# A change to a kernel

A Trainium2 kernel in Tile. Each change is traced through the code before it is run; then its result is given, and at the end why.

## The inputs

From the reference program:

~~~python
D_MODEL = 1024
BATCH = 1
SEQ = 256
DEPTH = 2
HEAD_DIM = 64
NSA_Q_HEADS = 8
NSA_KV_HEADS = 2
NSA_GROUP = NSA_Q_HEADS // NSA_KV_HEADS
NSA_WIDTH = NSA_Q_HEADS * HEAD_DIM
CMP_LEN = 32
CMP_STRIDE = 16
CMP_HIDDEN = 256
SEL_LEN = 64
SEL_TOPK = 16
WINDOW = 512
NSA_Q_BLOCK = 64
ROPE_THETA = 10000.0
HALF_DIM = HEAD_DIM // 2
FORCED_SCORE = 1e9
NEG_INF = -1e30
CONV_WIDTH = 256
CONV_LEN = 31
S5_WIDTH = 256
S5_GROUP_CH = 16
S5_GROUPS = S5_WIDTH // S5_GROUP_CH
S5_STATE = 64
DT_MIN = 1e-3
DT_MAX = 1e-1
MIX_WIDTH = NSA_WIDTH + CONV_WIDTH + S5_WIDTH
KV_WIDTH = 6 * NSA_KV_HEADS * HEAD_DIM
GATE_WIDTH = 3 * NSA_Q_HEADS
IN_WIDTH = NSA_WIDTH + KV_WIDTH + GATE_WIDTH + 2 * CONV_WIDTH + S5_WIDTH
SPLIT_POINTS = (NSA_WIDTH,
                NSA_WIDTH + KV_WIDTH,
                NSA_WIDTH + KV_WIDTH + GATE_WIDTH,
                NSA_WIDTH + KV_WIDTH + GATE_WIDTH + 2 * CONV_WIDTH)
D_FF = 2816
N_EXPERTS = 8
TOP_K = 2
D_FF_EXPERT = 3584
N_MOE = DEPTH // 2
~~~

The reference program's inputs, by name, type and shape:

~~~text
x: float32 [1, 256, 1024]
p: float32 [2, 1, 256, 256]
positions: int32 [1, 256]
w_in: float32 [2, 1024, 2072]
w_out: float32 [2, 1024, 1024]
cmp_pe: float32 [2, 2, 32, 64]
cmp_w1: float32 [2, 2, 2048, 256]
cmp_b1: float32 [2, 2, 256]
cmp_w2: float32 [2, 2, 256, 64]
cmp_b2: float32 [2, 2, 64]
conv_w: float32 [2, 31, 256]
conv_b: float32 [2, 256]
conv_ln_g: float32 [2, 256]
conv_ln_b: float32 [2, 256]
s5_a_re: float32 [2, 16, 64]
s5_a_im: float32 [2, 16, 64]
s5_log_dt: float32 [2, 16]
s5_b_re: float32 [2, 16, 64, 16]
s5_b_im: float32 [2, 16, 64, 16]
s5_c_re: float32 [2, 16, 16, 64]
s5_c_im: float32 [2, 16, 16, 64]
s5_d: float32 [2, 256]
s5_glu_w: float32 [2, 256, 256]
s5_glu_b: float32 [2, 256]
ffn_w1: float32 [1, 1024, 2816]
ffn_w3: float32 [1, 1024, 2816]
ffn_w2: float32 [1, 2816, 1024]
moe_router: float32 [1, 1024, 8]
moe_w1: float32 [1, 8, 1024, 3584]
moe_w3: float32 [1, 8, 1024, 3584]
moe_w2: float32 [1, 8, 3584, 1024]
ple_gate_w: float32 [2, 1024, 1024]
ple_gate_b: float32 [2, 1024]
ple_proj: float32 [2, 256, 1024]
ln_g: float32 [2, 3, 1024]
ln_b: float32 [2, 3, 1024]
~~~

## The kernel

This version passes the check below. Parts that the changes do not touch are left out, as marked.

~~~python
import math
from contextlib import ExitStack, contextmanager
import concourse.bass as bass
import concourse.tile as tile
from concourse import mybir
F32 = mybir.dt.float32
F32R = mybir.dt.float32r
I32 = mybir.dt.int32
U32 = mybir.dt.uint32
AF = mybir.ActivationFunctionType
ALU = mybir.AluOpType
AX = mybir.AxisListType
P = 128
D = 1024
S = 256
TT = S // P
KT = D // P
DEPTH = 2
IN_W = 2072
D_FF = 2816
D_FFE = 3584
NE = 8
ALPHA = (2 * DEPTH) ** 0.25
LN_EPS = 1e-5
NEG = -1e30
NB = 15
_C = {}
# ... lines 28 to 32 left out
C_TOT = _cw
_L = {}
# ... lines 35 to 40 left out
L_TOT = _lw + (_lw % 2)
# ... lines 42 to 56 left out
def square_consts():
    import numpy as np
    r = np.arange(P)
    c = (np.eye(P), np.where(r[None, :] <= r[:, None], 0.0, NEG), (r[:, None] < r[None, :]) * 1.0, np.ones((P, P)), np.broadcast_to(r, (P, P)))
    return np.concatenate(c, 1).astype(np.float32)
# ... lines 62 to 91 left out
def tap_table(w):
    import numpy as np
    t = np.zeros((DEPTH, TP, CG, NG, NI, CG), np.float32)
    v = np.concatenate([w, np.zeros((DEPTH, 1, NG * CG), np.float32)], 1).reshape(DEPTH, NI, TP, NG, CG)
    for c in range(CG):
        t[:, :, c, :, :, c] = v[..., c].transpose(0, 2, 3, 1)
    return t.reshape(DEPTH, P, NG * NI * CG)
# ... lines 99 to 118 left out
PI_MAX = 3.1415925
LATER = ("oh", "ol", "kr", "cy", "uz", "u5")
TORD = (1, 0)
ORDER = (4, 5, 0, 1, 2, 3, 6, 7)
SEQ = ("ascawcswwwwacwcwasasssaavsaswwwaaa", "accawwswcscawwsawsasasvsawaaswawaw")
POOLW = (0, 2, 4, 6)
POOLN = ((6, 7, 8, 9), (4, 9, 10, 11))
POOLA = ((4,), (0, 1, 2, 3, 4))
RB = 4
EARLY = 8
RBN = 2
OV = 2
HB = 4
GRP = 2
SM = 64
OVF = 1
BK = 33
KCV = (1, 2)
GH = 3
RH = 7
PJ = 8
KL = 4
GK = (9,)
GT = ("tr", "tr", "one", "one")
GT0 = ("o", "y", "bu", "s")
CHUNKS = ((0, 1024), (1024, 1024), (2048, 1024), (3072, 512))
TP, CG, NG, NI = 4, 32, 8, 8
UW = S + TP * (NI - 1)
HALVES = [slice(0, 512), slice(512, 1024)]
THIRDS = [slice(0, 512), slice(512, 768), slice(768, 1024)]
RG = (0, 0)
RW = (0, 0)
PG = (HALVES, THIRDS)
PW = (HALVES, THIRDS)
class Trunk:
    def __init__(self, ctx, tc, a, out):
        self.tc, self.nc, self.a, self.out = tc, tc.nc, a, out
        pool = lambda name, bufs, **k: ctx.enter_context(tc.tile_pool(name=name, bufs=bufs, **k))
        self.cp = pool("cp", 1)
        self.st = pool("st", 1)
        self.xp = pool("xp", 1)
        self.new_xT()
        self.sm = pool("sm", 2)
        self.ring, self.nload = [(self.st, "raw", RB)] * RB, 0
        self.pre = []
        self.todo = []
        self.late = []
    @contextmanager
    def after(self, *insts):
        with ExitStack() as st:
            for i in insts:
                st.enter_context(self.tc.issue_after(i.ins))
            yield
    @contextmanager
    def psum(self, name, **tags):
        with self.tc.tile_pool(name=name, bufs=1, space=bass.MemoryType.PSUM) as ps:
            old = getattr(self, "ps", None)
            self.ps = (ps, tags)
            yield
            self.ps = old
    def bank(self, tag, name, banks=1):
        ps, tags = self.ps
        if tag == "one":
            turn = [t for t, n in tags.items() if t != "tr" for _ in range(n)]
            tag = turn[self.turn % len(turn)]
            self.turn += 1
        return ps.tile([P, 512 * banks], F32, tag=tag, name=name, bufs=tags[tag])
    def acc(self, name="acc"):
        return self.bank("acc", name, 2).rearrange("p (a b) -> p a b", a=2)
    def tr(self, name="tr"):
        return self.bank("tr", name)
    def pair(self, name, tag="one"):
        return [self.bank(tag, name) for _ in range(2)]
    def C(self, n, w, off=0):
        return self.c[:, _C[n] + off : _C[n] + off + w]
    def load(self, src, a, b):
        v = self.room(F32, "wraw")[:, : a * b].rearrange("p (a b) -> p a b", a=a)
        self.loaded = self.nc.sync.dma_start(v, src)
        return v
    def room(self, dt, name):
        pool, tag, n = self.ring[self.nload % len(self.ring)]
        self.nload += 1
        return pool.tile([P, 2048], dt, tag=tag, name=name, bufs=n)
    def turned(self, *less):
        n = self.nload % len(self.ring)
        return [r for r in self.ring[n:] + self.ring[:n] if r[:2] not in less]
    def parts(self, raw, a, b, low=None):
        nc = self.nc
        step = max(1, 1024 // b)
        for i0 in range(0, a, step):
# ... lines 209 to 211 left out
            both = self.st.tile([P, 2, 1024], F32R, tag="hl", name="whl", bufs=HB)
# ... lines 213 to 217 left out
    def stream(self, src, a, b):
        yield from self.parts(self.pre.pop(0) if self.pre else self.load(src, a, b), a, b)
    def lazy(self, src, a, b, k0):
        box = []
        def raw():
            if not box:
                box.append(self.load(src, a, b))
            return box[0]
        step = max(1, 1024 // b)
        def piece(i0):
            got = []
            def get():
                if not got:
                    m = min(step, a - i0)
                    got.extend((k0 + i0 + i, h, l) for i, h, l in self.parts(raw()[:, i0 : i0 + m], m, b))
                return got
            return get
        return [piece(i0) for i0 in range(0, a, step)]
    def mm3(self, dst, xh, xl, wh, wl, start, stop):
        mm = self.nc.tensor.matmul
        mm(dst, xh, wh, start=start, stop=False)
        mm(dst, xl, wh, start=False, stop=False)
        return mm(dst, xh, wl, start=False, stop=stop)
    def split(self, dh, dl, src, low=None):
        h = self.hi = self.nc.scalar.activation(dh, src, AF.Copy)
        return h, (low or self.nc.vector).tensor_tensor(dl, src, dh.bitcast(F32), op=ALU.subtract)
    def split_scaled(self, hi, lo, t, f):
        self.nc.scalar.activation(hi, t, AF.Copy, scale=f)
        self.nc.vector.scalar_tensor_tensor(lo, t, f, hi.bitcast(F32), op0=ALU.mult, op1=ALU.subtract)
        return [(hi[:, i], lo[:, i]) for i in range(2)]
    def new_whole_xT(self):
        self.xh, self.xl = self.cp.tile([P, KT, S], F32, tag="xh", name="xw"), None
    def new_xT(self, dt=F32R):
        self.xh, self.xl = (self.cp.tile([P, KT, S], dt, tag=n, name=n) for n in ("xh", "xl"))
# ... lines 252 to 255 left out
        ps = self.tr("xtr")
# ... lines 257 to 264 left out
    def gelu(self, t, u):
        nc = self.nc
        nc.scalar.activation(t, u, AF.Square, scale=math.sqrt(0.044715))
        nc.vector.scalar_tensor_tensor(t, t, 1.0, u, op0=ALU.add, op1=ALU.mult)
        nc.scalar.activation(t, t, AF.Tanh, scale=math.sqrt(2.0 / math.pi))
    def range_reduce(self, ang, sc, ni, nf):
        nc = self.nc
        nc.vector.tensor_scalar(ni, ang, INV_2PI, None, op0=ALU.mult)
        nc.vector.tensor_copy(nf, ni)
        r = sc[:, 0]
        nc.vector.scalar_tensor_tensor(r, nf, -PI_C1, ang, op0=ALU.mult, op1=ALU.add)
        nc.vector.scalar_tensor_tensor(r, nf, -PI_C2, r, op0=ALU.mult, op1=ALU.add)
        nc.vector.scalar_tensor_tensor(r, nf, -PI_C3, r, op0=ALU.mult, op1=ALU.add)
        nc.vector.tensor_scalar(nf, r, math.pi / 2, -2 * math.pi, op0=ALU.is_gt, op1=ALU.mult)
        nc.vector.scalar_tensor_tensor(sc[:, 1], r, math.pi / 2, nf, op0=ALU.add, op1=ALU.add)
        nc.vector.tensor_scalar(sc, sc, PI_MAX, -PI_MAX, op0=ALU.min, op1=ALU.max)
    def setup(self):
# ... lines 282 to 284 left out
        xT = self.st.tile([P, 2048], F32, tag="raw", name="wraw", bufs=RB).rearrange("p (k t) -> p k t", k=KT)
# ... lines 286 to 290 left out
        self.c = self.s5p.tile([P, C_TOT], F32, name="c")
        nc.sync.dma_start(self.c, a["consts"])
        sq = self.lp.tile([P, 2, D], F32, tag="lnp", name="sq", bufs=1).rearrange("p a d -> p (a d)")[:, : 5 * P]
        nc.sync.dma_start(sq, a["squares"])
        self.pos = cp.tile([P, TT], I32, name="pos")
# ... lines 296 to 299 left out
        self.eps = cp.tile([P, 1], F32, name="eps")
        nc.vector.memset(self.eps, LN_EPS)
        sqr = cp.tile([P, 5, P], F32R, name="sqr")
        nc.gpsimd.tensor_copy(sqr.rearrange("p a b -> p (a b)"), sq)
        self.identr, self.causr, self.trir, self.onesr = (sqr[:, i] for i in range(4))
        self.ident, self.one, self.slot = (sqr[:, i].bitcast(F32) for i in (0, 3, 4))
        self.kTz = cp.tile([P, 2, 2, S], F32, tag="kTz", name="kTz")
        self.kbz = self.s5p.tile([P, 2, 16], F32, name="kbz")
        self.rcos = self.s5p.tile([P, TT, 64], F32, name="rcos")
        self.rsin = self.s5p.tile([P, TT, 64], F32, name="rsin")
    def load_x(self):
        self.x = self.xp.tile([P, TT, D], F32, tag="x", name="x")
        self.nc.sync.dma_start(self.x, self.a["x"][0].rearrange("(t p) d -> p t d", p=P))
    def layer_params(self, l, queue):
        pk = self.s5p.tile([P, L_TOT], F32, tag="pk", name="pk")
        queue.dma_start(pk, self.a["params"][l])
        self.col = lambda n, w=1, off=0: pk[:, _L[n] + off : _L[n] + off + w]
        self.nc.vector.tensor_scalar(self.col("s5_glu_b", 2), self.col("s5_glu_b", 2), 0.5, None, op0=ALU.mult)
    def layer_tables(self, scr, rope):
        nc, col = self.nc, self.col
        at = 0
        def T(w=8):
            nonlocal at
            at += w
            return scr[:, at - w : at]
        two = lambda t: t.rearrange("p (k n) -> p k n", k=2)
        are, aim = col("are", 8), col("aim", 8)
        mag = self.s5p.tile([P, 8], F32, tag="mag", name="mag")
# ... lines 328 to 348 left out
        ps, spare = two(T(512)), T(512)
# ... lines 350 to 378 left out
        E = self.ep.tile([P, 2, 8, 256], F32, tag="E", name="E")
        tmp = spare.rearrange("p (j u b) -> p j u b", j=2, u=16)
        CT = self.s5p.tile([P, 3, 8, 32], F32, tag="CT", name="CT")
# ... lines 382 to 410 left out
    def ln_params(self, l, i, pool=None, tag="lnp", queue=None):
        t = (pool or self.lp).tile([P, 2, D], F32, tag=tag, name="lnp", bufs=1)
        (queue or self.nc.gpsimd).dma_start(t.rearrange("p a d -> p (a d)"), self.a["lnp"][l, i : i + 1, :].to_broadcast([P, 2 * D]))
        return t
    def layer_norm(self, r, fill, lnp, out, done, pieces=HALVES):
        nc, sm = self.nc, self.sm
        cols = HALVES
        st = sm.tile([P, 3, 6], F32, tag="bst", name="bst")[:, : len(pieces)]
# ... lines 419 to 423 left out
        mv = sm.tile([P, 2], F32, tag="mv", name="mv")
        nc.vector.bn_aggr(mv, st)
        rs = sm.tile([P, 1], F32, tag="rs", name="rs")
# ... lines 427 to 436 left out
    def residual(self, acc, x):
        return lambda c: self.nc.vector.scalar_tensor_tensor(x[:, c], x[:, c], ALPHA, at(acc, c), op0=ALU.mult, op1=ALU.add)
    def square_parts(self, order, raw, low):
        nc = self.nc
        out = {}
        for n, k in enumerate(order):
            if n % 2 == 0:
                both = self.st.tile([P, 2, D], F32R, tag="hl", name="whi", bufs=HB)
# ... lines 445 to 450 left out
            yield out
    def square(self, acc, lh, ll, parts, order, bias=None, pieces=HALVES, rows=KT // 2):
        first = order[:rows]
        seq = [(k, c) for k in first for c in pieces] + [(k, c) for c in pieces for k in order[rows:]]
# ... lines 455 to 464 left out
    def mixer(self, l, mp):
# ... lines 466 to 468 left out
        tk = lambda tt: slice(tt * P, (tt + 1) * P)
        mm = nc.tensor.matmul
        flat = mp.tile([P, 2, 16, 2, 16], F32, tag="flat", name="flat")
        upad = mp.tile([P, 2, UW + TP], F32, tag="upad", name="upad")
# ... lines 473 to 478 left out
        def kv_columns():
            kv = [self.acc(f"kv{tt}") for tt in range(TT)]
            def mms(tt, k, wh, wl):
                for h, (c0, c1) in enumerate(((0, 512), (512, 792))):
                    m = self.mm3(kv[tt][:, h, : c1 - c0], xh[:, k, tk(tt)], xl[:, k, tk(tt)], wh[:, c0:c1], wl[:, c0:c1], k == 0, k == 7)
                return m
            held = []
            for ku in range(4):
                if ku == 2:
                    yield kv
                for kk, wh, wl in self.stream(w[:, 2 * ku : 2 * ku + 2, 512:1304], 2, 792):
# ... lines 490 to 492 left out
                    if late:
                        held.append((k, wh, wl))
                        if k < HB - 1:
                            continue
# ... lines 497 to 499 left out
                    else:
                        mms(1, k, wh, wl)
                    if cv is not None:
                        advance(cv, KCV[l])
            yield kv
        cv = None
        kvs = kv_columns()
        if l:
            next(kvs)
        za = [self.tr(f"z{i}") for i in range(3)]
        for ku in range(4):
            for kk, wh, wl in self.stream(w[:, 2 * ku : 2 * ku + 2, 1304:2072], 2, 768):
# ... lines 512 to 519 left out
        sg = mp.tile([P, 2, S], F32, tag="csg", name="csg")
        nc.scalar.activation(sg, z2[1], AF.Tanh, scale=0.5)
        nc.vector.scalar_tensor_tensor(upad[:, :, 30 : 30 + S], sg, 1.0, z2[0], op0=ALU.add, op1=ALU.mult)
        u5 = mp.tile([P, 2, S], F32, tag="u5", name="u5")
        nc.vector.tensor_copy(u5, z2[2])
        if l == 0:
            scr = self.xp.tile([P, 2048], F32, tag="pp", name="scr")
            with self.tc.issue_after(self.first[0].ins), self.tc.issue_after(self.first[1].ins):
                tables = self.layer_tables(scr, True)
            advance(tables)
        mix = [None] * KT
        cy = mp.tile([P, 2, S], F32, tag="cy", name="cy")
        cv = self.conv_taps(l, mp, upad, cy)
        s5 = self.s5_layer(l, mp, u5, mix)
        for kv in kvs:
            pass
        kr = mp.tile([P, TT, 3, P], F32, tag="kr", name="kr")
        vv = mp.tile([P, TT, 3, P], F32, tag="vv", name="vv")
        gt = mp.tile([P, TT, 24], F32, tag="gt", name="gt")
        def rope(dst, src, tt, nb, nh):
            n = nb * nh
            m1 = mp.tile([P, 8, 64], F32, tag="s5t1", name="rm1", bufs=2)
            m2 = mp.tile([P, 8, 64], F32, tag="s5t2", name="rm2", bufs=2)
            M1 = m1[:, :n].rearrange("p (b h) d -> p b h d", b=nb)
            M2 = m2[:, :n].rearrange("p (b h) d -> p b h d", b=nb)
            cb = self.rcos[:, tt].unsqueeze(1).unsqueeze(1)
            sb = self.rsin[:, tt].unsqueeze(1).unsqueeze(1)
            nc.vector.tensor_mul(M1, src, cb.to_broadcast([P, nb, nh, 64]))
            nc.vector.tensor_mul(M2[:, :, :, 32:64], src[:, :, :, 0:32], sb[:, :, :, 0:32].to_broadcast([P, nb, nh, 32]))
            nc.vector.tensor_mul(M2[:, :, :, 0:32], src[:, :, :, 32:64], sb[:, :, :, 32:64].to_broadcast([P, nb, nh, 32]))
            return nc.vector.tensor_add(dst, M1, M2)
        for tt in range(TT):
            f = kv[tt].rearrange("p a (b e) -> p (a b) e", e=256)[:, 0:3]
            hd = lambda t: t.rearrange("p b (h d) -> p b h d", h=2)
            nc.scalar.activation(vv[:, tt], f[:, :, P:], AF.Copy)
            nc.scalar.activation(gt[:, tt], kv[tt][:, 1, 256:280], AF.Tanh, scale=0.5)
            rope(hd(kr[:, tt]), hd(f[:, :, 0:P]), tt, 3, 2)
        nc.vector.tensor_scalar(gt, gt, 0.5, 0.5, op0=ALU.mult, op1=ALU.add)
        cmp = self.compress(l, mp, flat, kr, vv, gt, lambda: qT)
        qa = [self.tr(f"qa{tt}") for tt in range(TT)]
        for ku in range(2):
            for kk, wh, wl in self.stream(w[:, 4 * ku : 4 * ku + 4, 0:512], 4, 512):
                k = 4 * ku + kk
                for tt in range(TT):
                    qlast = self.mm3(qa[tt], xh[:, k, tk(tt)], xl[:, k, tk(tt)], wh, wl, k == 0, k == 7)
            if ku == 0:
                advance(cmp, 1)
        advance(cv)
        advance(cmp, 1)
        qT = mp.tile([P, 4, S], F32, tag="qT", name="qT")
        for tt in range(TT):
            qr = mp.tile([P, 4, 2, 64], F32, tag="pT", name="qr", bufs=2)
            rlast = rope(qr.rearrange("p g v d -> p v g d"), qa[tt].rearrange("p (v g d) -> p v g d", v=2, g=4), tt, 2, 4)
            ps = self.tr("qTp")
            for g in range(4):
                nc.tensor.transpose(ps[:, g * P : (g + 1) * P], qr[:, g].rearrange("p v d -> p (v d)"), self.ident)
            qcopy = nc.scalar.activation(qT[:, :, tk(tt)], ps.rearrange("p (g t) -> p g t", g=4), AF.Copy, scale=0.125)
        ps = self.tr("kTp")
        for b in range(2):
            for tt in range(TT):
                nc.tensor.transpose(ps[:, (b * 2 + tt) * P : (b * 2 + tt + 1) * P], kr[:, tt, 1 + b], self.ident)
        p3 = ps.rearrange("p (b t) -> p b t", b=2)
        nc.scalar.activation(self.kTz[0:64, :, 0], p3[0:64], AF.Copy)
        nc.scalar.activation(self.kTz[64:128, :, 1], p3[64:128], AF.Copy)
        self.order = [qlast.ins, rlast.ins, qcopy]
        def rest():
            if l == 0:
                with self.after(self.loaded):
                    self.load_x()
                    lnp = self.ln_params(l, 0, queue=nc.sync)
            wo = a["w_out"][l].rearrange("(k p) f -> p k f", p=P)
            raws, lows = {}, {}
            def raw(k):
                u = k // 2
                if u not in raws:
                    raws[u] = self.load(wo[:, 2 * u : 2 * u + 2], 2, D)
                return raws[u][:, k % 2]
            for k in ORDER[:6:2]:
                raw(k)
            for k in ORDER[::2]:
                pool, tag, n = (self.st, "raw", RB) if len(lows) < 3 else (self.xp, "pp", 1)
                lows[k // 2] = pool.tile([P, 2, D], F32R, tag=tag, name="wlo2", bufs=n)
            raw(ORDER[6])
            gens = {"c": cmp, "s": s5, "v": self.conv(l, mp, cy, mix), "a": self.attention(l, mp, qT, cmp, vv, gt, mix)}
            sp = self.square_parts(ORDER, raw, lambda k: lows[k // 2][:, k % 2])
            parts = None
            for g in SEQ[l]:
                if g == "v":
                    advance(gens[g])
                elif g == "w":
                    parts = next(sp, parts)
                else:
                    advance(gens[g], 1)
            for g in "csva":
                advance(gens[g])
            self.new_xT()
            for parts in sp:
                pass
            pj = self.ple_proj(l, mp) if l + 1 < DEPTH else iter(())
            advance(pj, 1)
            if l:
                lnp = self.ln_params(l, 0)
            x = self.x
            for n, tt in enumerate(TORD):
                acc = [self.bank(t, f"wo{n}") for t in (("y", "bu"), ("s", "s", "o")[: len(PW[l])])[n]]
                with self.tc.issue_after(end.ins) if n else ExitStack():
                    pieces = PW[l] if n else HALVES
                    end = self.square(acc, lambda k: mix[k][0][:, tk(tt)], lambda k: mix[k][1][:, tk(tt)], parts, ORDER, None, pieces, RW[l] if n else KT // 2)
                if n:
                    with self.after(end):
                        advance(pj, PJ)
                todo = (lambda *a: self.late.append(a)) if n and l % 2 == 0 else self.make_xT
                norm = lambda: self.layer_norm(x[:, tt], self.residual(acc, x[:, tt]), lnp, x[:, tt], lambda h, c: todo(x[:, tt], tt, h), pieces)
                if n and l % 2:
                    self.last = end, norm
                else:
                    norm()
            advance(pj)
        return rest
    def compress(self, l, mp, flat, kr, vv, gt, qt):
# ... lines 640 to 642 left out
        sm = self.sm
        tk = lambda tt: slice(tt * P, (tt + 1) * P)
        gts = gt.rearrange("p t (v g b) -> p t g v b", v=2, b=3)
        for j, src in enumerate((kr, vv)):
            ps = self.tr("cT")
            for v in range(2):
                for tt in range(TT):
# ... lines 650 to 653 left out
            cT = mp.tile([P, 2, S], F32, tag="pT", name="cT", bufs=2)
            pv = ps.rearrange("p (v t) -> p v t", v=2)
            nc.scalar.activation(cT[0:64], pv[0:64], AF.Copy)
            nc.vector.memset(cT[64:128, :, S - 1 : S], 0.0)
            nc.scalar.activation(cT[64:128, :, 0 : S - 1], pv[64:128, :, 1:S], AF.Copy)
            blk = cT.rearrange("p v (n i r) -> p v i n r", i=8, r=2)
            for hf in range(2):
# ... lines 661 to 664 left out
                    op=ALU.add,
                )
        yield
        ps = self.tr("cmph")
        ws = []
        for j in range(2):
            w1 = a["cmp_w1"][l, j].rearrange("(i p) f -> p i f", p=P)
            ws.append([self.load(w1[:, u * 8 : u * 8 + 8], 8, 256) for u in range(2)])
        for i in range(0, 16, 2):
            for j in range(2):
                for q in range(2):
                    r = (2 * j + q) * 32
                    mm(ps[r : r + 32, 0:256], flat[:, j, i + q].rearrange("p v n -> p (v n)"), ws[j][i // 8][:, i % 8 + q], start=(i == 0), stop=(i == 14))
        yield
        hid = mp.tile([P, 256], F32, tag="chid", name="chid")
        nc.scalar.activation(hid, ps[:, 0:256], AF.Copy)
        ps = self.tr("cmpt")
        for c in range(2):
            mm(ps[:, c * 64 : c * 64 + 64], hid[:, c * P : (c + 1) * P], self.C("sum", 64), start=True, stop=True)
        hk = mp.tile([P, 2, 32], F32, tag="hk", name="hk")
        hv = mp.tile([P, 2, 4, 32], F32, tag="hv", name="hv")
        ut = mp.tile([P, 2, 2, 2, 32], F32, tag="chid", name="cu")
# ... lines 687 to 695 left out
        yield
        ps = self.tr("cmpo")
        w2k = col("w2k", 256).rearrange("p (c m) -> p c m", c=2)
        w2v = col("w2v", 128).rearrange("p (c d) -> p c d", c=2)
# ... lines 700 to 706 left out
        vr = mp.tile([P, 64], F32, tag="vr", name="vr")
        nc.vector.scalar_tensor_tensor(vr, ps[:, 64:128], 0.5, col("b2v", 64), op0=ALU.mult, op1=ALU.add)
        VB = mp.tile([P, 8, 64], F32, tag="VB", name="VB")
        nc.gpsimd.tensor_tensor(VB, vr.unsqueeze(1).to_broadcast([P, 8, 64]), self.C("vbm", 8).unsqueeze(2).to_broadcast([P, 8, 64]), op=ALU.mult)
        self.VB = VB
        yield
        ps = self.tr("cs")
        for tt in range(TT):
            for g in range(4):
                c0 = (tt * 4 + g) * 32
                mm(ps[:, c0 : c0 + 32], qt()[:, g, tk(tt)], self.kbz.rearrange("p v n -> p (v n)"), start=True, stop=True)
        full = [P, TT, 8, NB]
        sv = ps[:, :256].rearrange("p (t h n) -> p t h n", t=TT, h=8)[:, :, :, :NB]
        cmk = lambda n: self.C(n, 32).rearrange("p (t n) -> p t n", t=TT)[:, :, :NB].unsqueeze(2).to_broadcast(full)
        pc = mp.tile([P, TT, 8, 16], F32, tag="pc", name="pc")
# ... lines 722 to 724 left out
        mx = sm.tile([P, TT, 8], F32, tag="cmx", name="cmx")
# ... lines 726 to 730 left out
        su = sm.tile([P, TT, 8], F32, tag="csu", name="csu")
# ... lines 732 to 736 left out
        nc.vector.tensor_tensor(s1, s1, bc(su), op=ALU.mult)
        ps = self.tr("cpT")
        for tt in range(TT):
            nc.tensor.transpose(ps[:, tk(tt)], pc[:, tt].rearrange("p h n -> p (h n)"), self.ident)
        pcT = mp.tile([P, S], F32, tag="pcT", name="pcT")
        nc.scalar.activation(pcT, ps[:, :S], AF.Copy)
        self.pcT = pcT
    def attention(self, l, mp, qT, cmp, vv, gt, mix):
# ... lines 745 to 747 left out
        vs = lambda v: slice(v * 64, v * 64 + 64)
        tk = lambda tt: slice(tt * P, (tt + 1) * P)
        oh = None
        item = 0
        for tt in TORD:
# ... lines 753 to 757 left out
            for b in range(2):
                for g0 in range(0, 4, ng):
# ... lines 760 to 764 left out
                    mx = sm.tile([P, 4], F32, tag="mx", name="mx", bufs=3)[:, :nh]
                    nc.vector.tensor_reduce(mx, s3, axis=AX.X, op=ALU.max, negate=True)
                    p = mp.tile([P, 1024 if item % 3 == 2 else 512], F32, tag="flat" if item % 3 == 2 else "p", name="p", bufs=1 if item % 3 == 2 else 2)[:, :512].rearrange("p (h k) -> p h k", h=nh)
                    su = sm.tile([P, 4], F32, tag="su", name="su", bufs=3)[:, :nh]
# ... lines 769 to 776 left out
                    else:
                        for h in range(nh):
                            nc.scalar.activation(p[:, h], p[:, h], AF.Copy, scale=su[:, h : h + 1])
                    ps = self.tr("pT")
                    for n, (kt, v, g) in enumerate((kt, v, g) for kt in range(tt + 1) for v in range(2) for g in range(ng)):
                        nc.tensor.transpose(ps[:, n * P : (n + 1) * P], p[:, g * 2 + v, tk(kt)], self.ident)
                    pT = mp.tile([P, 512], F32, tag="pT", name="pT", bufs=2)
                    nc.scalar.activation(pT, ps, AF.Copy)
                    for n, (kt, v) in enumerate((kt, v) for kt in range(tt + 1) for v in range(2)):
                        mm(o[vs(v), g0 * P : g0 * P + w], vv[:, kt, 1 + b, vs(v)], pT[:, n * w : (n + 1) * w], start=(b == 0 and g0 == 0 and kt == 0), stop=False)
                    yield
            advance(cmp)
            for g in range(4):
                mm(o[:, g * P : (g + 1) * P], self.VB[:, 2 * g : 2 * g + 2].rearrange("p v d -> p (v d)"), self.pcT[:, tk(tt)], start=False, stop=(g == 3))
            if oh is None:
                oh, ol = (mp.tile([P, 4, S], F32R, tag=t, name=t) for t in ("oh", "ol"))
                mix[0:4] = [(oh[:, g], ol[:, g]) for g in range(4)]
            self.split(oh[:, :, tk(tt)], ol[:, :, tk(tt)], o.rearrange("p (g t) -> p g t", g=4))
    def conv_taps(self, l, mp, upad, y):
        nc = self.nc
        mm = nc.tensor.matmul
        half = NG // 2
        u = [mp.tile([P, half, UW], F32, tag=t, name="cu4") for t in ("oh", "ol")]
        quarter = lambda q: slice(q * CG, (q + 1) * CG)
        for g in range(NG):
            ct, q = divmod(g, half)
            ps = self.tr("rep")
            for s in range(TP):
                mm(ps[quarter(s), :UW], self.ident[:, quarter(q)], upad[:, ct, s : s + UW], start=True, stop=True)
            nc.scalar.activation(u[ct][:, q], ps[:, :UW], AF.Copy)
            if g == NG - 1:
                w = self.load(self.a["taps"][l].rearrange("p (g m) -> p g m", g=NG), NG, NI * CG)
            yield
        ps = self.tr("cps").rearrange("p (c t) -> p c t", c=2)
        for ct in range(2):
            for i in range(NI):
                for q in range(half):
                    mm(ps[quarter(q), ct], w[:, ct * half + q, i * CG : (i + 1) * CG], u[ct][:, q, TP * i : TP * i + S], start=(i == 0), stop=(i == NI - 1))
            nc.scalar.activation(y[:, ct], ps[:, ct], AF.Identity, scale=0.5, bias=self.col("conv_b", 1, ct))
    def conv(self, l, mp, y, mix):
        nc = self.nc
        col = self.col
        mm = nc.tensor.matmul
        yield
        ps = self.bank("bu", "cmean")
        with self.tc.issue_after(self.order[0]):
            for ct in range(2):
                mm(ps[:, :S], self.one, y[:, ct], start=(ct == 0), stop=(ct == 1))
        nc.vector.scalar_tensor_tensor(y, ps[:, :S].unsqueeze(1).to_broadcast([P, 2, S]), -1.0 / 256, y, op0=ALU.mult, op1=ALU.add)
        sq = mp.tile([P, 2, S], F32, tag="csg", name="csq")
        nc.scalar.activation(sq, y, AF.Square)
        ps = self.bank("bu", "cvar")
        for ct in range(2):
            mm(ps[:, :S], self.one, sq[:, ct], start=(ct == 0), stop=(ct == 1))
        rs = mp.tile([P, 2, UW + TP], F32, tag="upad", name="crs")[:, 0, :S]
        nc.scalar.activation(rs, ps[:, :S], AF.Sqrt, bias=self.eps, scale=1.0 / 256)
        nc.vector.reciprocal(rs, rs)
        nc.vector.tensor_tensor(y, y, rs.unsqueeze(1).to_broadcast([P, 2, S]), op=ALU.mult)
        for ct in range(2):
            nc.scalar.activation(y[:, ct], y[:, ct], AF.Identity, scale=col("conv_ln_g", 1, ct), bias=col("conv_ln_b", 1, ct))
        o = mp.tile([P, 2, S], F32, tag="csg", name="co")
        nc.scalar.activation(o, y, AF.Tanh, scale=0.5)
        nc.vector.scalar_tensor_tensor(o, o, 1.0, y, op0=ALU.add, op1=ALU.mult)
        mix[4:6] = self.split_scaled(*(mp.tile([P, 2, S], F32R, tag=t, name=n) for t, n in (("kr", "ch"), ("cy", "cl"))), o, 0.5)
    def s5_layer(self, l, mp, u5, mix):
# ... lines 842 to 844 left out
        mm = nc.tensor.matmul
        BT = col("BT", 512).rearrange("p (t k s) -> p t k s", t=2, k=2)
        glu = col("glu", 512).rearrange("p (k c) -> p k c", k=2)
        y = self.bank("y", "ya").rearrange("p (c t) -> p c t", c=2)
        self.new_xT(F32)
        for ct in range(2):
            hs = []
            for q in range(4):
                j = 4 * ct + q
                r = slice(q * 32, q * 32 + 32)
                ps = self.bank("bu", "bu").rearrange("p (k t) -> p k t", k=2)
                with self.tc.issue_after(self.order[0]):
                    for k in range(2):
                        mm(ps[:, k], BT[r, ct, k], u5[r, ct], start=True, stop=True)
                eb = lambda k: E[:, k, j].unsqueeze(1).to_broadcast([P, 2, S])
                t1 = mp.tile([P, 2, S], F32, tag="s5t1", name="s5t1", bufs=2)
                t2 = mp.tile([P, 2, S], F32, tag="s5t2", name="s5t2", bufs=2)
                with self.tc.issue_after(self.order[1]):
                    nc.vector.tensor_mul(t1, ps, eb(0))
                    nc.vector.tensor_mul(t2, ps, eb(1))
# ... lines 865 to 867 left out
                h = mp.tile([P, 2, S], F32, tag="s5h", name="s5h", bufs=2)
# ... lines 869 to 872 left out
                nc.gpsimd.tensor_tensor(es, h, eb(1), op=ALU.mult)
                hs.append(((0, ea[:, 0]), (1, es[:, 1]), (2, ea[:, 1]), (2, es[:, 0])))
                if q < 3:
                    yield
            for n in range(4):
                for q in range(4):
                    var, src = hs[q][n]
                    mm(y[q * 32 : q * 32 + 32, ct], CT[:, var, 4 * ct + q], src, start=(n == 0), stop=(n == 3))
# ... lines 881 to 884 left out
        t = mp.tile([P, 2, S], F32, tag="s5t2", name="s5g", bufs=2)
        self.gelu(t, z)
        nc.vector.scalar_tensor_tensor(z, t, 1.0, z, op0=ALU.add, op1=ALU.mult)
        ps = self.bank("bu", "glu").rearrange("p (c t) -> p c t", c=2)
        sg = mp.tile([P, 2, S], F32, tag="s5t1", name="s5sg", bufs=2)
        for ct in range(2):
            for k in range(2):
                mm(ps[:, ct], glu[:, k, ct * P : (ct + 1) * P], z[:, k], start=(k == 0), stop=(k == 1))
            nc.scalar.activation(sg[:, ct], ps[:, ct], AF.Tanh, bias=col("s5_glu_b", 1, ct), scale=0.25)
        nc.vector.scalar_tensor_tensor(z, sg, 1.0, z, op0=ALU.add, op1=ALU.mult)
        sp = mp.tile([P, 4, S], F32R, tag="uz", name="sp")
        mix[6:8] = self.split_scaled(sp[:, 0:2], sp[:, 2:4], z, 0.25)
    def ple_proj(self, l, mp):
        nc, a = self.nc, self.a
        n = 2 * S
        def split(raw, hi, lo):
            nc.scalar.activation(hi, raw, AF.Copy)
            nc.gpsimd.tensor_tensor(lo, raw, hi.bitcast(F32), op=ALU.subtract)
            return hi, lo
        raw = mp.tile([P, 2, UW + TP], F32, tag="upad", name="pin").rearrange("p a b -> p (a b)")[:, :n]
        nc.sync.dma_start(raw.rearrange("p (k t) -> p k t", k=2), a["pT"][l].rearrange("(k p) t -> p k t", p=P))
        pin = mp.tile([P, 2, n], F32R, tag="qT", name="ps")
        ph, pl = (t.rearrange("p (k t) -> p k t", k=2) for t in split(raw, pin[:, 0], pin[:, 1]))
        w = {}
        for tag, k, h in (("s5h", 0, 0), ("flat", 0, 1), ("pT", 1, 0), ("p", 1, 1)):
            raw = mp.tile([P, n], F32, tag=f"s5t{k + 1}", name="pwr", bufs=2)
            nc.sync.dma_start(raw, a["ple_proj"][l, k * P : (k + 1) * P, h * n : (h + 1) * n])
            if tag == "flat":
                both = mp.tile([P, 2, n], F32R, tag=tag, name="pw")
                to = both[:, 0], both[:, 1]
            else:
                to = [mp.tile([P, n], F32R, tag=tag, name="pw", bufs=2) for _ in range(2)]
            w[k, h] = split(raw, *to)
        yield
        self.pp = self.xp.tile([P, TT, D], F32, tag="pp", name="pp")
        for tt in range(TT):
            ts = slice(tt * P, (tt + 1) * P)
            for h in range(2):
                hs = slice(h * 512, (h + 1) * 512)
                ps = self.bank(("o", "y", "bu", "o")[2 * tt + h], "pp")
                for k in range(2):
                    if k:
                        yield
                    self.mm3(ps, ph[:, k, ts], pl[:, k, ts], *w[k, h], k == 0, k == 1)
                nc.scalar.activation(self.pp[:, tt, hs], ps, AF.Copy, scale=0.5)
                yield
    def ple_late(self, l):
# ... lines 932 to 934 left out
        self.pp = self.xp.tile([P, TT, D], F32, tag="pp", name="pp")
# ... lines 936 to 938 left out
        for tt in range(TT):
            ts = slice(tt * P, (tt + 1) * P)
            for h in range(2):
                hs = slice(h * 512, (h + 1) * 512)
                ps = self.bank("one", "pp")
                for k in range(2):
                    self.nc.tensor.matmul(ps, pT[:, k, ts], w[:, k, hs], start=(k == 0), stop=(k == 1))
                self.nc.scalar.activation(self.pp[:, tt, hs], ps, AF.Copy, scale=0.5)
                yield
    def ple_load(self, l):
        w = self.a["ple_gate_w"][l].rearrange("(k p) f -> p k f", p=P)
        return (self.load(w[:, 2 * u : 2 * u + 2], 2, D) for u in range(4))
    def ple_bias(self, l, raw, out):
        nc = self.nc
        src = self.a["ple_gate_b"][l : l + 1, :]
        nc.gpsimd.memset(raw[0:BK], 0.0)
        for r in (0, BK - 1):
            nc.gpsimd.dma_start(raw[r : r + 1], src)
        nc.gpsimd.tensor_copy(out[0:BK], raw[0:BK])
        lo = slice(BK - 1, BK)
        nc.gpsimd.tensor_tensor(out[lo], raw[lo], out[lo].bitcast(F32), op=ALU.subtract)
        return out
# ... lines 961 to 970 left out
        for tt in range(TT):
# ... lines 972 to 977 left out
            def fill(c):
                g = at(acc, c)
                nc.scalar.activation(g, g, AF.Tanh, scale=0.5)
                nc.vector.scalar_tensor_tensor(e[:, c], g, 1.0, e[:, c], op0=ALU.add, op1=ALU.mult)
                nc.vector.scalar_tensor_tensor(e[:, c], x[:, tt, c], ALPHA, e[:, c], op0=ALU.mult, op1=ALU.add)
            def done(h, c):
                if l == DEPTH - 1:
                    nc.sync.dma_start(self.out[0, ts, c], x[:, tt, c])
                elif tt:
                    self.late.append((x[:, tt], tt, h))
                else:
                    self.make_xT(x[:, tt], tt, h)
            self.layer_norm(e, fill, lnp, x[:, tt], done, pieces)
    def dense(self, l, fp):
# ... lines 992 to 994 left out
        NK = D_FF // P
        hh = fp.tile([P, NK, S], F32R, tag="hh", name="hh")
        hl = fp.tile([P, NK, S], F32R, tag="hl", name="hl")
        ts = lambda tt: slice(tt * P, (tt + 1) * P)
        c0 = 0
        while c0 < D_FF:
# ... lines 1001 to 1016 left out
            h = fp.tile([P, TT, 512], F32, tag="h", name="h", bufs=2)
# ... lines 1018 to 1029 left out
            if c0 == 1024 and l + 1 < DEPTH:
                self.layer_params(l + 1, nc.gpsimd)
                with self.tc.issue_after(si.ins), self.tc.issue_after(mu.ins):
                    advance(self.layer_tables(fp.tile([P, 2 * D], F32, tag="scr", name="scr"), False))
        lnp = self.ln_params(l, 1)
# ... lines 1035 to 1045 left out
        bias = self.ple_bias(l, fp.tile([P, TT, 512], F32, tag="h", name="gb", bufs=2).rearrange("p a b -> p (a b)"), fp.tile([P, D], F32R, tag="gbr", name="gbr"))
        normed = [self.layer_norm(x[:, tt], self.residual(acc[tt], x[:, tt]), lnp, x[:, tt], lambda h, c: self.make_xT(x[:, tt], tt, h)) for tt in range(TT)]
        low = [fp.tile([P, 4, D], F32R, tag=t, name="glo") for t in ("hh", "hl")]
        self.ple_gate(l, raws, lambda k: low[k // 4][:, k % 4], normed[0], bias, self.ln_params(l, 2))
    def moe(self, l, mp):
# ... lines 1051 to 1056 left out
        comb = mp.tile([P, TT, NE], F32, name="comb")
        self.ring.append((mp, "raw", 1))
        self.pre = [self.load(*s) for s in self.expert_loads(j, 0)[:EARLY]]
        th = mp.tile([P, TT, D], F32R, tag="th", name="th")
        tl = mp.tile([P, TT, D], F32R, tag="tl", name="tl")
        y = self.x
        slots = self.slot
        Da = self.cp.tile([P, 2, TT, 2, P], F32R, tag="kTz", name="Dm")
        def one_hot(e, tt):
            Dm = Da[:, e // 2 % 2]
            for i in range(2):
                self.dml = nc.vector.tensor_scalar(Dm[:, tt, i], slots, rank[:, tt, e + i : e + i + 1], sel[:, tt, e + i : e + i + 1], op0=ALU.is_equal, op1=ALU.mult)
            return Dm[:, tt].rearrange("p i s -> p (i s)")
        def split(tt):
            nc.scalar.activation(th[:, tt], self.x[:, tt], AF.Copy)
            return nc.gpsimd.tensor_tensor(tl[:, tt], self.x[:, tt], th[:, tt].bitcast(F32), op=ALU.subtract)
        def weights():
            wt = mp.tile([P, TT, 2], F32, name="rwt")
            den = mp.tile([P, TT], F32, name="rden")
# ... lines 1076 to 1086 left out
        A, B = TORD
# ... lines 1088 to 1114 left out
        ps = self.tr("cnt")
        for tt in range(TT):
            mm(ps[:, 0:NE], self.onesr, selr[:, tt], start=(tt == 0), stop=(tt == 1))
        cnt = mp.tile([P, NE], F32, name="cnt")
        nc.vector.tensor_copy(cnt, ps[:, 0:NE])
        cint = mp.tile([1, 1 + NE], I32, name="cint")
        nc.vector.tensor_copy(cint[:, 1:], cnt[0:1])
        advance(got)
        cmax = mp.tile([P, 1], F32, name="cmax")
# ... lines 1124 to 1126 left out
        rank2 = mp.tile([P, TT, NE], F32, name="rank2")
        nc.vector.tensor_scalar(cnt, cnt, float(SM), float(P - SM), op0=ALU.is_le, op1=ALU.mult)
        nc.vector.tensor_tensor(rank2, rank, cnt.unsqueeze(1).to_broadcast([P, TT, NE]), op=ALU.add)
        for tt in TORD:
            with self.after(lo):
                nc.gpsimd.tensor_scalar(y[:, tt], self.x[:, tt], ALPHA, None, op0=ALU.mult)
        def norm(tt):
            normed.append(self.layer_norm(y[:, tt], None, lnp, y[:, tt], lambda h, c: self.make_xT(y[:, tt], tt, h)))
            return normed[-1]
        normed = []
        def pair(e):
            advance(self.gather(th, tl, [one_hot(e, tt) for tt in range(TT)], S, GT))
        for e in range(NE):
# ... lines 1140 to 1152 left out
            D2 = mp.tile([P, TT, P], F32, tag="D2", name="D2")
# ... lines 1154 to 1160 left out
            if e == NE - 2:
                lnp = self.ln_params(l, 1, mp, "tl")
                more = mp.tile([P, 2, D], F32R, tag="th", name="more")
                bias = self.ple_bias(l, mp.tile([P, D], F32, tag="h2", name="gb"), more[:, 0])
        advance(self.ple_late(l))
        raws = list(self.ple_load(l))
        lnp = self.ln_params(l, 2, mp, "tl")
        self.ple_gate(l, raws, None, normed[0], bias, lnp)
    def expert_loads(self, j, e):
        w = [self.a[nm][j, e].rearrange("(k p) f -> p k f", p=P) if isinstance(e, int) else self.a[nm][j, bass.ds(e, 1)].rearrange("o (k p) f -> p (o k) f", p=P) for nm in ("moe_w1", "moe_w3", "moe_w2")]
        out = []
        for c0, cw in CHUNKS:
            ku = 2048 // cw
            out += [(v[:, u * ku : (u + 1) * ku, c0 : c0 + cw], ku, cw) for v in w[:2] for u in range(KT // ku)]
        return out + [(w[2][:, 2 * u : 2 * u + 2], 2, D) for u in range(D_FFE // P // 2)]
    def gather(self, th, tl, Dm, n, tags, into=None):
        nc = self.nc
        banks = [self.bank(t, "xe") for t in tags]
        for tt in TORD:
            if tt == TORD[1]:
                if into is None:
                    into = self.xh = self.cp.tile([P, KT, S], F32, tag="xh", name="xe")
# ... lines 1183 to 1196 left out
    def flush(self):
        while self.todo:
            self.todo.pop(0)()
    def either(self, n, emit):
        if n is None:
            emit(False)
        else:
            with self.tc.If(n > SM) as many:
                emit(False)
            with many.Else():
                emit(True)
        self.flush()
    def expert(self, mp, loads, n, xe, Dm, D2, comb, y, ahead=None, done=None):
# ... lines 1210 to 1214 left out
        def pair(name):
            acc = self.pair(name)
            if n is not None:
                for h in range(2):
                    nc.vector.memset(acc[h][rows[1 - h]], 0.0)
            return acc
        hts = []
        def turn(ci, hw, hbs):
            nb = hw // P
            ht = mp.tile([P, 2 * nb, P], F32, tag=f"h{ci}", name="ht", bufs=1)
# ... lines 1225 to 1234 left out
        DT = []
        for ci, (c0, cw) in enumerate(CHUNKS):
# ... lines 1237 to 1242 left out
                    def emit(few):
                        for u, w in enumerate(ws):
                            for i in range(ku):
                                k = (u0 + u) * ku + i
                                for h in range(2):
                                    wk = w[:, i, h * hw : (h + 1) * hw]
                                    dst, x = (acc[h][rows[h], :hw], xe[:, k, 0:SM]) if few else (acc[h][:, :hw], xe[:, k])
                                    mm(dst, x, wk, start=k == 0, stop=k == KT - 1)
# ... lines 1251 to 1253 left out
            for h in range(2):
                hb = mp.tile([P, 512], F32, tag="hb", name="hb", bufs=2)
# ... lines 1256 to 1259 left out
            if ci == 0:
                def turn_slots():
                    t = mp.tile([P, 2, TT, P], F32R, tag="DT", name="DT", bufs=1)
                    ps = self.tr("DT")
                    for i, src in enumerate([v.bitcast(F32) for v in Dm] + D2):
                        nc.tensor.transpose(ps[:, i * P : (i + 1) * P], src, self.ident)
                    nc.scalar.activation(t.rearrange("p h t s -> p (h t s)"), ps, AF.Copy)
                    DT.append(t)
                self.todo.append(turn_slots)
        acc = pair("mo")
        NK = D_FFE // P
        for g in range(0, NK // 2, GRP):
            ws = get()
            def emit(few):
                for u, w in enumerate(ws):
                    for i in range(2):
                        k = 2 * (g + u) + i
                        ht, hf = hts[k]
                        for h in range(2):
                            dst, x = (acc[h][rows[h]], ht[:, rows[hf]]) if few else (acc[h], ht)
                            mm(dst, x, w[:, i, h * 512 : (h + 1) * 512], start=k == 0, stop=k == NK - 1)
# ... lines 1281 to 1284 left out
        for h in range(2):
            ot = mp.tile([P, 2, 512], F32R, tag=f"h{h}", name="ot", bufs=1)
# ... lines 1287 to 1306 left out
    def overflow(self, j, mp, Dm, cint, th, tl, rank, sel, comb, y):
        nc, tc, a, sm = self.nc, self.tc, self.a, self.sm
        most = nc.values_load(cint[0:1, 0:1], min_val=0, max_val=S)
        with tc.If(most > P, preferred_fallthrough_block=False):
            num = mp.tile([P, 1], F32, name="num")
            nc.vector.memset(num, 0.0)
            with tc.For_i(0, NE, 1) as e:
                here = nc.values_load(cint[0:1, bass.ds(e + 1, 1)], min_val=0, max_val=S)
                with tc.If(here > P):
                    oe = sm.tile([P, NE], F32, tag="oe", name="oe")
                    nc.vector.tensor_scalar(oe, self.slot[:, :NE], num, None, op0=ALU.is_equal)
                    cols = sm.tile([P, 3, TT], F32, tag="oc", name="oc")
                    for q, src in enumerate((rank, sel, comb)):
                        t = sm.tile([P, TT, NE], F32, tag="ot", name="ot")
# ... lines 1321 to 1329 left out
    def make_late(self, *after):
        with self.after(*after):
            while self.late:
                self.make_xT(*self.late.pop(0))
    def run(self):
        tc, nc = self.tc, self.nc
        pool = lambda n: tc.tile_pool(name=n, bufs=1)
        with pool("lp") as self.lp, pool("ep") as self.ep, pool("s5p") as self.s5p:
            self.setup()
            self.mix(0)
            self.rest(0, self.dense)
            self.mix(1)
        self.rest(1, self.moe)
    def router_load(self, l):
        rr = self.s5p.tile([P, KT, NE], F32, tag="rr", name="rr")
        self.router = self.sm.tile([P, KT, 2 * NE], F32R, tag="rw", name="rw", bufs=1)
        self.nc.gpsimd.dma_start(rr, self.a["router"][l // 2])
        with self.after(*self.xlast):
            self.split(self.router[:, :, :NE], self.router[:, :, NE:], rr)
        self.route_tiles()
    def route_tiles(self):
        t = lambda n, w, dt=F32: self.sm.tile([P, TT, w], dt, tag=n, name=n, bufs=1)
        self.mx, self.ix = t("rmx", 8), t("rix", 8, U32)
        self.oh = t("roh", 2 * NE).rearrange("p t (i e) -> p t i e", i=2)
        self.selr, self.rank, self.lg = t("rsel", NE, F32R), t("rank", NE), t("rlg", NE)
# ... lines 1355 to 1357 left out
        tt = TORD[n]
        ts = slice(tt * P, (tt + 1) * P)
        bank = self.bank("s", "lg")
# ... lines 1361 to 1372 left out
        ps = bank[:, 2 * NE : 3 * NE]
# ... lines 1374 to 1376 left out
    def mix(self, l):
        if l % 2:
            self.router_load(l)
        pool = lambda n: self.tc.tile_pool(name=f"{n}{l}", bufs=1)
        with pool("mb") as mb, pool("mx") as mx:
            mp = Shared(mb, mx, LATER)
            with self.psum(f"pw{l}", acc=2, tr=4):
                rest = self.mixer(l, mp)
            self.open, self.turn = ExitStack(), 0
            self.open.enter_context(self.psum(f"pa{l}", s=3, o=1, y=1, bu=1, tr=2))
            rest()
    def rest(self, l, ffn):
        pool = lambda n: self.tc.tile_pool(name=f"{n}{l}", bufs=1)
        with self.open, pool("ra") as ra, pool("re") as re, pool("rd") as rd, pool("rb") as rb, pool("th") as th:
            if l % 2:
                self.ring = [(rb, "raw", RBN)] * RBN + [(self.st, "raw", RB)] * RB + [(self.xp, "pp", 1), (ra, "raw", 1)]
                self.ring += [(self.st, "hl", HB)] * HB + [(self.cp, "xl", 1)]
                self.ring += [(re, "raw", 2)] * 2
                self.nload = len(self.ring) - 2
                self.over = (rd, "raw", OV)
                self.ring += [self.over] * OV
            with pool("ff") as fp:
                ffn(l, Shared(fp, th, ("th", "tl")))
def at(acc, c):
    return acc[(0, None, 1, 2)[c.start // 256]][:, : c.stop - c.start]
class Shared:
    def __init__(self, pool, other, tags):
        self.pool, self.other, self.tags = pool, other, tags
    def tile(self, *args, **kw):
        return (self.other if kw.get("tag") in self.tags else self.pool).tile(*args, **kw)
def advance(gen, n=None):
    while n is None or n > 0:
        try:
            next(gen)
        except StopIteration:
            return
        if n is not None:
            n -= 1
def body(tc, a, out):
    with ExitStack() as ctx:
        Trunk(ctx, tc, a, out).run()
def kernel(**inputs):
# ... lines 1419 to 1424 left out
    for name, arr in lay_out(inputs).items():
        arrays[f"in_{name}_dram"] = arr
        aps[name] = nc.dram_tensor(f"in_{name}_dram", arr.shape, _mybir.dt.from_np(arr.dtype), kind="ExternalInput").ap()
    out = nc.dram_tensor("out_0_dram", (1, S, D), F32, kind="ExternalOutput").ap()
# ... lines 1429 to 1433 left out
~~~

## The check

Each version is built for the chip and then run in the instruction-level simulator with its race detector on. The run must end, and the outputs must be finite and agree with the reference within bounds. A version can fail by a data race, a semaphore race, a deadlock, NaN or inf, wrong values, a read of memory that it has not written, or a refusal by the build. The simulator fills memory that was never written with NaN and refuses most reads of bytes that still belong to an earlier tile. Tile gives a tile its slot at its first write; tiles of one tag take their slots in the order in which the code first writes them, while other ready work may be reordered; a deadlock over slots is found when the kernel is built.

## Change 1, to the kernel above

~~~diff
--- before.py
+++ after.py
@@ -120,7 +120,7 @@
 LATER = ("oh", "ol", "kr", "cy", "uz", "u5")
 TORD = (1, 0)
 ORDER = (4, 5, 0, 1, 2, 3, 6, 7)
-SEQ = ("ascawcswwwwacwcwasasssaavsaswwwaaa", "accawwswcscawwsawsasasvsawaaswawaw")
+SEQ = ("acsacwcswwwwacwcwasasssaavsaswwwaaa", "acccawwswcscawwsawsasasvsawaaswawaw")
 POOLW = (0, 2, 4, 6)
 POOLN = ((6, 7, 8, 9), (4, 9, 10, 11))
 POOLA = ((4,), (0, 1, 2, 3, 4))
@@ -564,16 +564,21 @@
                     qlast = self.mm3(qa[tt], xh[:, k, tk(tt)], xl[:, k, tk(tt)], wh, wl, k == 0, k == 7)
             if ku == 0:
                 advance(cmp, 1)
-        advance(cv)
-        advance(cmp, 1)
         qT = mp.tile([P, 4, S], F32, tag="qT", name="qT")
+        qrs = []
         for tt in range(TT):
             qr = mp.tile([P, 4, 2, 64], F32, tag="pT", name="qr", bufs=2)
             rlast = rope(qr.rearrange("p g v d -> p v g d"), qa[tt].rearrange("p (v g d) -> p v g d", v=2, g=4), tt, 2, 4)
+            qrs.append(qr)
+        self.order = [qlast.ins, rlast.ins]
+        advance(s5, 2)
+        advance(cv)
+        for tt in range(TT):
+            qr = qrs[tt]
             ps = self.tr("qTp")
             for g in range(4):
                 nc.tensor.transpose(ps[:, g * P : (g + 1) * P], qr[:, g].rearrange("p v d -> p (v d)"), self.ident)
-            qcopy = nc.scalar.activation(qT[:, :, tk(tt)], ps.rearrange("p (g t) -> p g t", g=4), AF.Copy, scale=0.125)
+            nc.scalar.activation(qT[:, :, tk(tt)], ps.rearrange("p (g t) -> p g t", g=4), AF.Copy, scale=0.125)
         ps = self.tr("kTp")
         for b in range(2):
             for tt in range(TT):
@@ -581,7 +586,6 @@
         p3 = ps.rearrange("p (b t) -> p b t", b=2)
         nc.scalar.activation(self.kTz[0:64, :, 0], p3[0:64], AF.Copy)
         nc.scalar.activation(self.kTz[64:128, :, 1], p3[64:128], AF.Copy)
-        self.order = [qlast.ins, rlast.ins, qcopy]
         def rest():
             if l == 0:
                 with self.after(self.loaded):
@@ -845,14 +849,14 @@
         mm = nc.tensor.matmul
         BT = col("BT", 512).rearrange("p (t k s) -> p t k s", t=2, k=2)
         glu = col("glu", 512).rearrange("p (k c) -> p k c", k=2)
-        y = self.bank("y", "ya").rearrange("p (c t) -> p c t", c=2)
+        y = None
         self.new_xT(F32)
         for ct in range(2):
             hs = []
             for q in range(4):
                 j = 4 * ct + q
                 r = slice(q * 32, q * 32 + 32)
-                ps = self.bank("bu", "bu").rearrange("p (k t) -> p k t", k=2)
+                ps = (self.tr("bu") if j < 2 else self.bank("bu", "bu")).rearrange("p (k t) -> p k t", k=2)
                 with self.tc.issue_after(self.order[0]):
                     for k in range(2):
                         mm(ps[:, k], BT[r, ct, k], u5[r, ct], start=True, stop=True)
@@ -874,6 +878,8 @@
                 hs.append(((0, ea[:, 0]), (1, es[:, 1]), (2, ea[:, 1]), (2, es[:, 0])))
                 if q < 3:
                     yield
+            if y is None:
+                y = self.bank("y", "ya").rearrange("p (c t) -> p c t", c=2)
             for n in range(4):
                 for q in range(4):
                     var, src = hs[q][n]
~~~

### Trace

1. The diff in order.
 - `SEQ`: layer 0 "ascawcs…" becomes "acsacwcs…", and layer 1 "acca…" becomes "accca…". Each string gains one `c` step.
 - mixer: the second `advance(cmp, 1)` is dropped. Both `qr` tiles (tag `pT`, bufs 2) are roped first. `self.order` is set earlier and loses `qcopy`. `advance(s5, 2)` now runs before `advance(cv)`, and the transposes follow.
 - the later `self.order` line is removed.
 - s5: `y` starts as None, and for j < 2 the `bu` bank comes from `self.tr("bu")`.
 - s5: `y = self.bank("y", "ya")` moves to the end of q = 3.

2. `qr`: tag `pT`, two slots. The earlier users are the two `cT` of compress segment 1, read by the block adds that segment emits. `qr0` and `qr1` take the two slots, both stay live until their transposes, and no other `pT` tile is written between them: segment 2 of cmp, s5 and cv have no printed `pT` tile. This closes on `tag="pT", name="qr", bufs=2`.

3. Do the `bu` banks exist where s5 now runs? In the mixer the open pool is `acc=2, tr=4`: 4 + 4 = 8 banks. `advance(s5, 2)` runs j = 0 and j = 1, stopping at each `yield` under `if q < 3`. Both take `tr`. j = 2 runs in `rest()`, where `bu=1` exists. `y` is made after q = 3 of ct = 0, also in `rest()`, where `y=1` exists. Before that, `qa0` and `qa1` hold two `tr` slots and are read by the ropes emitted earlier, so later `tr` tiles can rotate. The first s5 writes start with `issue_after(self.order[0])`, and `self.order` is already set one line above. That closes.

4. `self.new_xT(F32)` now runs inside the mixer. The new `xh`/`xl` take the one-buffer `cp` tags. The mixer's matmuls that read the old tiles are the z, kv and q matmuls through the names `xh`, `xl`, all emitted before `advance(s5, 2)`; `qlast` is the last of them. The release therefore depends only on earlier work. Parts of s5_layer that store into the new tiles are left out.

5. `self.order[2]` disappears. Printed readers are `self.order[0]` in conv and s5, and `self.order[1]` in s5. No printed line uses index 2; left-out lines of attention, compress and s5_layer are not guessed at.

6. Segment count of `cmp`. Segment 1 (the `cT` work) still runs at `if ku == 0: advance(cmp, 1)`. Segment 2 used to run in the mixer and holds:
 `ws.append([self.load(w1[:, u * 8 : u * 8 + 8], 8, 256) for u in range(2)])` for j = 0, 1.
 It now runs at the first `c` of `SEQ`, inside `rest()`. The `c` count is compensated, and `qt()` is only read in segment 5, so the values are in order. The four loads have moved behind other users of the ring, however. Is there room?

7. Ring users in `rest()`, before `SEQ` starts. In both layers here `self.ring` is `[(self.st, "raw", RB)] * RB` with RB = 4; it is enlarged only in `rest(1, …)`. Each slot is one [P, 2048] F32 tile.
 - `for k in ORDER[:6:2]: raw(k)`: k = 4, 0, 2 load units 2, 0, 1.
 - `lows`: three tiles on `(self.st, "raw", RB)`, for units 2, 0, 1; the fourth is on `pp`.
 - `raw(ORDER[6])`: loads unit 3.
 That makes seven `raw` tiles before the first `c`. Then come four more from segment 2: j0u0, j0u1, j1u0, j1u1.

8. How do seven fit into four slots in the passing code? Unit 2, 0, 1 take three slots; the low of unit 2 takes the fourth; unit 2's slot passes to the low of unit 0, unit 0's to the low of unit 1, unit 1's to unit 3. This is the order in which the `tile()` calls are made. By strict first writes, unit 3's DMA would precede the lows, and the passing code would have no slot for its first low. The passing code must therefore get the first order by some means (the body of square_parts is left out). Both orders are tried below.

9. Order as in step 8. Once unit 3 is split, the four slots are three lows plus one free. The lows are stationary until `square`, which takes `parts` and `mix`. Segment 2 then has one slot for four tiles. Its matmuls are
 `for i in range(0, 16, 2): for j in range(2): for q in range(2): … ws[j][i // 8][:, i % 8 + q]`.
 Trip i = 0: j = 0 reads j0u0, j = 1 reads j1u0. Trip i = 6 is the last to read j0u0 and j1u0. Trip i = 8 reads j0u1 and j1u1; i = 14 ends.
 j0u0 can go only after i = 6, j = 0. Before that in PE order stands i = 0, j = 1, which needs j1u0, the third tile loaded. So three of the four tiles must be resident together, and one slot exists.

10. Could the scheduler run all j = 0 matmuls first, cycling one slot? All these matmuls write one bank, `ps = self.tr("cmph")`, and TensorE instructions on one bank are kept in queue order by Tile. The Trainium skill's PSUM page adds that matmuls start and complete in program order. So i = 0, j = 1 stays ahead of i = 2, j = 0, and the escape is shut.

11. Could the lows be freed first? `square` reads `mix[k]` for k in `ORDER`, which includes 0 to 3. Those come from attention's `oh`/`ol`, written after `advance(cmp)`, from matmuls with `self.VB` and `self.pcT`. Both derive from `hid`, i.e. from `cmph`. So lows wait for square, square for attention, attention for segment 2, and segment 2 for the slots of the lows: a cycle.

12. The other order, by first write: units 2, 0, 1, 3 fill the slots. The first `c` precedes the first `w` in both new strings ("acsacw", "acccaw"), so j0u0 is next in line. A slot frees only when a unit is split, and the split of unit 2 needs its low tile, which stands behind the four loads. This is a cycle as well.

13. Before the change, the four loads came in the mixer, ahead of unit 2, and all readers of them were emitted there. They drained before `rest()` asked for the ring. The dropped `advance(cmp, 1)` is exactly what kept them ahead.

14. Remaining places: `cmph` is now in the `tr=2` pool of `pa`, one bank, which closes. Conv's `issue_after(self.order[0])` still finds `qlast`. No new operand is illegal for its engine; the `bu` bank is read by VectorE as before.

15. Weighing: the s5 move, the `qr` split and the bank choice close. The ring does not: four `cmp_w1` loads queue behind output-weight tiles that cannot be released until compress ends, in layer 0 already and under either slot order. A slot cycle of this kind is found when the kernel is built, before any value is computed. The forecast is a deadlock.

Verdict before the run: it deadlocks (chance of passing: 6 in 100).

### Result

The version deadlocked.

~~~text
DeadlockException: Deadlock detected!
Tile pk_1971 (needed by I-1972, InstDMACopy from kernel.py::315) is waiting for a slot of tag 'pk' (without tag= or offset=, a tile's tag is its name) of pool 's5p' (bufs=1); all of that tag's slots are held by pk_91.
Tile lnp_2629 (needed by I-2630, InstDMACopy from kernel.py::413) is waiting for a slot of tag 'lnp' (without tag= or offset=, a tile's tag is its name) of pool 'lp' (bufs=1); all of that tag's slots are held by lnp_823.
Tile p_1021 (needed by I-1023, InstActivation from kernel.py::774) is waiting for a slot of tag 'flat' of pool 'mb0' (bufs=1); all of that tag's slots are held by flat_119.
Tile s_1195 (needed by I-1196, InstMatmult from kernel.py::766) is waiting for a slot of tag 's' (without tag= or offset=, a tile's tag is its name) of pool 'pa0' (bufs=3); all of that tag's slots are held by s_1016, s_1075, s_1113.
Tile wraw_865 (needed by I-866, InstDMACopy from kernel.py::196) is waiting for a slot of tag 'raw' of pool 'st' (bufs=4); all of that tag's slots are held by wraw_825, wraw_827, wraw_829, wraw_863.
Tile ps_1432 (needed by I-1433, InstActivation from kernel.py::907) is waiting for a slot of tag 'qT' of pool 'mb0' (bufs=1); all of that tag's slots are held by qT_686.
If the tiles on a line above must be live at the same time, raise bufs= for their tag or give some of them another tag.
  line 1435, in kernel: with _tile.TileContext(nc) as tc:
~~~

## Trying a fix

Steps 7 to 13 found this fault. I-866 at line 196 waits for a slot of `raw` in `st` (bufs=4) for `wraw_865`, all held by `wraw_825`, `wraw_827`, `wraw_829`, `wraw_863`. The `flat_119` line follows: the stalled `cmph` matmuls read `flat`. The loads must precede `rest()`.

~~~diff
--- before.py
+++ after.py
@@ -121,5 +121,5 @@
 TORD = (1, 0)
 ORDER = (4, 5, 0, 1, 2, 3, 6, 7)
-SEQ = ("acsacwcswwwwacwcwasasssaavsaswwwaaa", "acccawwswcscawwsawsasasvsawaaswawaw")
+SEQ = ("asacwcswwwwacwcwasasssaavsaswwwaaa", "accawwswcscawwsawsasasvsawaaswawaw")
 POOLW = (0, 2, 4, 6)
 POOLN = ((6, 7, 8, 9), (4, 9, 10, 11))
@@ -574,4 +574,5 @@
         advance(s5, 2)
         advance(cv)
+        advance(cmp, 1)
         for tt in range(TT):
             qr = qrs[tt]
~~~

The four `cmp_w1` loads and all their matmuls are again emitted before the output weights ask for the ring, so those slots drain first. One `c` leaves each string. The early s5 steps, the paired ropes and the late `y` bank stay. In the mixer `cmph` keeps one of four `tr` banks, leaving three for `qTp` and `kTp`. The risk is a second slot cycle that the early s5 steps bring and the first fault hid. Chance of passing: 82 in 100.

The patched version passed the check.

The run confirms that returning `advance(cmp, 1)` to the mixer with one `c` fewer per string removes the deadlock; the patched version was not run on a chip. The patch cures the fault. It gives up moving segment 2 into `rest()`. The `SEQ` hunk was not tested alone. "Steps 7 to 13 found this fault" is too wide: only step 12 has the run's order. A larger `RB` is another place, not tried, so "The loads must precede `rest()`" says more than the run shows.

## Why change 1 failed

The rule, from the check's description: tiles of one tag take slots in the order the code first writes them.

For tag `raw` (RB = 4) that order is units 2, 0, 1, 3 of `w_out`, then the four `cmp_w1` tiles, then at later `w` steps the three low tiles. From the order of the ids, the first three holders are units 2, 0, 1, and the fourth is likely the first `cmp_w1` half. Unit 3 is likely gone already because its low lies in `pp`, not `raw`.

Units 2, 0, 1 release only after their lows are written, and those lows stand behind the waiting load. The lines of `square_parts` that write the lows are left out, so this rests on its arguments and on the holders in the message. The fourth holder releases only after matmuls that alternate j and so need the third load.

Before the change the mixer's second `advance(cmp, 1)` put the four loads and all their readers ahead of the `w_out` units.

On a chip. The build stops while the instructions are being ordered, so no program exists and nothing reaches a chip.

The trace in hindsight. Steps 6, 12 and 13 decided it.

Step 8 is false in "the passing code would have no slot for its first low": unit 3's low is the fourth entry, in `pp`, so unit 3 can release its slot to the first `raw` low. Its inference that the first order "must" hold falls with it, so the branch of steps 9 to 11 is not the run's order.

Step 7's "seven `raw` tiles before the first `c`" counts `tile()` calls; by first write there are four.

Step 12 has the right order and cycle, but misses that unit 3 could be split and pass its slot to one `cmp_w1` tile. Step 15 repeats the miss in "cannot be released until compress ends": unit 3 needs no `raw` slot for its low, and units 2, 0 and 1 wait for their lows, not for the end of compress.

Steps 4, 5 and 8 touched left-out lines. The s5 move and the `qr` split also stand in the patched version.

To carry over. When a step that first writes tiles of a tag moves past other users of that tag, list the tag's first writes in code order, not its `tile()` calls. Wherever all slots are held, check that at least one holder can be released without the next tile in the list or any after it.
